# A change to a kernel

A Trainium2 kernel in Tile for eight cores. Each change is traced through the code before it is run; then its result is given, and at the end why.

## The inputs

From the reference program:

~~~python
D_MODEL = 1024
BATCH = 1
SEQ = 1024
DEPTH = 2
EPS = 1e-6
N_EVEN = (DEPTH + 1) // 2
N_ODD = DEPTH // 2
CONV_WIDTH = D_MODEL // 2
CONV_KERNEL = 31
MLSTM_HEADS = 4
MLSTM_HEAD_DIM = (D_MODEL // 2) // MLSTM_HEADS
MLSTM_WIDTH = MLSTM_HEADS * MLSTM_HEAD_DIM
MLSTM_QK_CONV = 4
MLSTM_CHUNK = 64
EVEN_IN = 2 * CONV_WIDTH + 4 * MLSTM_WIDTH + 2 * MLSTM_HEADS
GLA_HEADS = 4
GLA_KEY_DIM = (D_MODEL // 2) // GLA_HEADS
GLA_VAL_DIM = D_MODEL // GLA_HEADS
GLA_KW = GLA_HEADS * GLA_KEY_DIM
GLA_VW = GLA_HEADS * GLA_VAL_DIM
GLA_GATE_RANK = 16
GLA_TAU = 16.0
GLA_CHUNK = 64
ODD_IN = 2 * GLA_KW + 2 * GLA_VW + GLA_GATE_RANK
FFN_HIDDEN = -(-8 * D_MODEL // (3 * 256)) * 256
kernel_name = "hybrid_conv_mlstm_gla_trunk"
~~~

The reference program's inputs, by name, type and shape, before any split over the cores:

~~~text
x: bfloat16 [1, 1024, 1024]
mix_norm_g: bfloat16 [2, 1024]
ffn_norm_g: bfloat16 [2, 1024]
ffn_w1: bfloat16 [2, 1024, 2816]
ffn_w3: bfloat16 [2, 1024, 2816]
ffn_w2: bfloat16 [2, 2816, 1024]
ev_w_in: bfloat16 [1, 1024, 3080]
ev_conv_w: bfloat16 [1, 31, 512]
ev_conv_b: bfloat16 [1, 512]
ev_ln_g: bfloat16 [1, 512]
ev_ln_b: bfloat16 [1, 512]
ev_qk_conv_w: bfloat16 [1, 4, 1024]
ev_qk_conv_b: bfloat16 [1, 1024]
ev_gate_b: bfloat16 [1, 8]
ev_head_g: bfloat16 [1, 512]
ev_w_out: bfloat16 [1, 1024, 1024]
od_w_in: bfloat16 [1, 1024, 3088]
od_gate_w2: bfloat16 [1, 16, 512]
od_gate_b: bfloat16 [1, 512]
od_head_g: bfloat16 [1, 1024]
od_w_out: bfloat16 [1, 1024, 1024]
final_norm_g: bfloat16 [1024]
~~~

## The kernel

This version passes the check below. Parts that the changes do not touch are left out, as marked.

~~~python
import math
import concourse.bass as bass
from concourse import mybir
from concourse import masks
from concourse.libnrt import PhysicalAddress, logical_to_physical_core_id
from concourse.kernels.custom_comms.subchip_allgather import get_dma_mask_from_physical
F32 = mybir.dt.float32
BF = mybir.dt.bfloat16
U8 = mybir.dt.uint8
ACT = mybir.ActivationFunctionType
OP = mybir.AluOpType
AX = mybir.AxisListType
ET = mybir.EngineType
P = 128
T = 1024
D = 1024
HID = 2816
NH = HID // 128
EPS = 1e-6
GROUP = [list(range(8))]
NA = 7
NX = 4
NB = 7
NC = NH // 2
GP = [(0, 4), (4, 8), (8, NC)]
def input_shard_spec():
    eight = ("core_a", "core_b", "hbm")
    return {
        "ev_conv_w": (None, None, eight),
        "ev_conv_b": (None, eight),
    }
def kernel(tc, ins, outs):
    with tc.manual_schedule(engines={ET.SP, ET.PE, ET.Activation, ET.DVE, ET.Pool}):
        body(tc, ins, outs)
def body(tc, ins, outs):
# ... lines 36 to 47 left out
    def ps(shape, dt=F32):
        return psp.tile(shape, dt, tag="ps", name="ps")
    x = ins["x"][0]
    SYNC = mybir.DependencyInfo(mybir.DependencyClass.Sync, mybir.DependencyReason.DATA)
    def phys(arm, r):
        node = arm.node_id_4
        return logical_to_physical_core_id(arm.logical - arm.logical % 8 + r, node, trn_type="TRN2")
    class Exchanges:
        def __init__(self, outs, n=None):
            self.cm = tc.collective(replica_groups=GROUP, shared_outs=outs, sems=n or len(outs))
            self.cc = self.cm.__enter__()
            self.n = 0
        def sem(self):
            self.n += 1
            return self.cc.sems[self.n - 1]
        def send(self, out, in_, **kind):
            recv = self.sem()
            inc = self.cc.remote_dma_broadcast_einops(out, in_, remote_sem=recv, **kind)
            self.cc.wait_inc(recv, inc, acquire=[out])
            return self.cc.last_trigger
        def pair(self, out, in_):
            recv = self.sem()
            for arm in tc.SwitchCoreId([ET.Pool]):
                rank = arm.logical % 8
                count = 0
                for r in (rank ^ 1, rank):
                    pa = PhysicalAddress.from_phys(phys(arm, r), node_id=arm.node_id_4)
                    mask = get_dma_mask_from_physical(arm.pa.phys, pa.phys)
                    count += bin(mask).count("1")
                    self.cc.remote_dma(out[:, rank % 2], in_, remote_sem=recv, pid=pa.pnc, routing_id=pa.rid, dma_engine_mask=mask)
                assert count == 32
            return lambda: self.cc.wait_inc(recv, 32, acquire=[out])
        def p2p(self, sends, sources, acquire):
            recv = self.sem()
            want = set()
            for arm in tc.SwitchCoreId([ET.Pool]):
                rank = arm.logical % 8
                for r, out, in_ in sends(rank):
                    pa = PhysicalAddress.from_phys(phys(arm, r), node_id=arm.node_id_4)
                    mask = get_dma_mask_from_physical(arm.pa.phys, pa.phys)
                    self.cc.remote_dma(out, in_, remote_sem=recv, pid=pa.pnc, routing_id=pa.rid, dma_engine_mask=mask)
                want.add(sum(bin(get_dma_mask_from_physical(phys(arm, q), phys(arm, rank))).count("1") for q in sources(rank)))
            (count,) = want
            return lambda: self.cc.wait_inc(recv, count, acquire=acquire)
        def close(self):
            self.cm.__exit__(None, None, None)
    A2A = dict(rearrange="R p S c -> S p R c")
    AG = dict(repeat="R p c -> S p R c")
    gate = [None]
    def load(out, in_):
        d = nc.sync.dma_start(out=out, in_=in_)
        if gate[0] is not None:
            tc.add_manual_dep(d.ins, gate[0].ins.name, SYNC, reason="loads behind the exchange")
            gate[0] = None
        return d
    xt = act.tile([P, 8, D], BF, name="xt", tag="xt")
# ... lines 104 to 107 left out
    prA = const.tile([32, P], BF, name="prA")
# ... lines 109 to 114 left out
    w1 = act.tile([P, 8, 386], BF, name="w1")
# ... lines 116 to 122 left out
    gbr = const.tile([1, 2], BF, name="gbr")
    load(gbr[0:1, 0:1], ins["ev_gate_b"][0:1, bass.ds(hd, 1)])
    load(gbr[0:1, 1:2], ins["ev_gate_b"][0:1, bass.ds(hd + 4, 1)])
    zeros = const.tile([P, 512], BF, name="zeros")
    nc.gpsimd.memset(zeros[:], 0.0)
    ident = const.tile([P, P], BF, name="ident")
    masks.make_identity(nc, ident[:])
    prB = const.tile([64, P], BF, name="prB")
    nc.gpsimd.memset(prB[:], 0.0)
    for ph in range(2):
        nc.gpsimd.dma_start(out=prB[1 - ph : 32 - ph, 64 * ph : 64 * ph + 64], in_=ins["ev_conv_w"][0])
    for ph in range(2):
        nc.gpsimd.dma_start(out=prB[32:33, 64 * ph : 64 * ph + 64], in_=ins["ev_conv_b"][:, :])
    load(w1[:, :, 128:192], wi[:, :, bass.ds(pid * 64, 64)])
    load(w1[:, :, 192:256], wi[:, :, bass.ds(pid * 64 + 512, 64)])
# ... lines 138 to 143 left out
    xo = keep.tile([P, D], BF, name="xo")
    load(xo[:], x[bass.ds(pid * P, P), :])
    def bcast(ap1d, n, name):
        t = keep.tile([P, n], BF, name=name)
        load(t[:], ap1d.partition_broadcast(P))
        return t
    hg1 = bcast(ins["ev_head_g"][0, bass.ds(pid * 64, 64)], 64, "hg1")
    gw2 = const.tile([17, P], BF, name="gw2")
# ... lines 152 to 154 left out
    wo1 = [keep.tile([P, 4, D], BF, name="wo1%d" % i, tag=("wo", "wob")[i]) for i in range(2)]
# ... lines 156 to 158 left out
    class Pieces:
# ... lines 160 to 174 left out
        def load(self, pool, count, tag):
            for _ in range(count):
                i = len(self.tiles)
                if i >= len(self.src):
                    return
                ap, shape = self.src[i]
                t = pool.tile(shape, BF, name="w%d" % i, tag=tag)
                load(t[:], ap)
                self.tiles.append(t)
        def load_x(self, count):
            if self.t4 is None:
                self.t4 = xp.tile([P, NX, 2048], BF, name="wx", tag="xT")
            t4 = self.t4
            for j in range(self.nx, self.nx + count):
                ap, shape = self.src[len(self.tiles)]
                t = t4[:, j, 0 : shape[1] * shape[2]].rearrange("p (a b) -> p a b", b=shape[2])
                load(t, ap)
                self.tiles.append(t)
            self.nx += count
    ff0 = Pieces(0)
    ff0.load(ffw, 2, "ffw")
    mhalf = const.tile([P, 8], F32, name="mhalf")
    nc.gpsimd.memset(mhalf[:], -0.5)
    eps_t = const.tile([P, 1], F32, name="eps_t")
    nc.gpsimd.memset(eps_t[:], EPS)
    lnb = const.tile([P, 1], F32, name="lnb")
    nc.gpsimd.memset(lnb[:], -0.5 * math.log(128.0))
    ones1 = const.tile([1, P], BF, name="ones1")
    nc.gpsimd.memset(ones1[:], 1.0)
    id2 = const.tile([P, 64], BF, name="id2")
    nc.gpsimd.tensor_tensor(out=id2[:], in0=ident[:, 0:64], in1=ident[:, 64:128], op=OP.add)
    ident32 = const.tile([P, P], F32, name="ident32")
    nc.gpsimd.tensor_copy(ident32[:], ident[:])
    tri = const.tile([P, P], F32, name="tri")
    nc.gpsimd.memset(tri[:], 1.0)
    nc.gpsimd.affine_select(out=tri[:], in_=tri[:], compare_op=OP.is_ge, fill=0.0, base=0, pattern=[[1, P]], channel_multiplier=-1)
    ones = const.tile([P, P], F32, name="ones")
    nc.gpsimd.memset(ones[:], 1.0)
    big = const.tile([P, P], F32, name="big")
    nc.gpsimd.memset(big[:], 0.0)
    nc.gpsimd.affine_select(out=big[:], in_=big[:], compare_op=OP.is_ge, fill=1e30, base=0, pattern=[[1, P]], channel_multiplier=-1)
    def pow_rs(t):
        nc.gpsimd.tensor_tensor(out=t, in0=t, in1=mhalf[:, 0 : t.shape[1]], op=OP.pow)
    def split(hi, lo, src):
        nc.vector.tensor_copy(hi, src)
        nc.vector.tensor_tensor(out=lo, in0=src, in1=hi, op=OP.subtract)
    def bcast_rows(pr, hi, lo, n):
        for i in range(n):
            nc.tensor.matmul(pr[:, 128 * i : 128 * i + 128], lhsT=hi[:, i : i + 1].to_broadcast([P, P]), rhs=ident[:], start=True, stop=False)
            nc.tensor.matmul(pr[:, 128 * i : 128 * i + 128], lhsT=lo[:, i : i + 1].to_broadcast([P, P]), rhs=ident[:], start=False, stop=True)
    xT = xp.tile([P, 8, T], BF, name="xT", tag="xT")
    st8 = act.tile([P, 8], F32, name="st8")
    rs8 = act.tile([P, 8], F32, name="rs8")
    rsh = act.tile([P, 8], BF, name="rsh")
    rsl = act.tile([P, 8], BF, name="rsl")
    rsr = act.tile([P, T], F32, name="rsr", tag="rsr")
    vx = act.tile([P, 8, 130], BF, name="vx")
    nc.gpsimd.memset(vx[:, :, 64:65], 1.0)
    tog = vx[:, :, 65:129]
    gt = act.tile([P, 8, 2], F32, name="gt")
    ust = act.tile([P, 15 + 512], BF, name="ust")
    nc.gpsimd.memset(ust[:, 0:15], 0.0)
    zq = act.tile([P, T + 3], BF, name="zq")
    nc.gpsimd.memset(zq[:, 0:3], 0.0)
    qo = act.tile([P, T], BF, name="qo")
    qk = act.tile([P, 2, T], BF, name="qk")
    rcc = act.tile([P, 8, 64], BF, name="rcc")
    rch = act.tile([P, 8, 66], BF, name="rch")
    def pair_tiles(name):
        fTo = keep.tile([P, 8, 128], BF, name="fTo" + name, tag="fTo")
        XS = keep.tile([P, 2, 512], F32, name="XS" + name, tag="XS")
        RS = keep.tile([P, 3], F32, name="RS" + name, tag="RS")
        return fTo, XS, RS
    pair0 = pair_tiles("0")
    ex1 = Exchanges([qk[:], rcc[:], rch[:]] + [t[:] for t in pair0], 5)
    def front(i):
        pt = ps([P, 8, 128], BF)
        for k in range(8):
            nc.tensor.transpose(pt[:, k, :], xt[:, i, 128 * k : 128 * k + 128], ident[:])
        nc.vector.tensor_copy(xT[:, :, 128 * i : 128 * i + 128], pt[:])
        junk = work.tile([P, D], BF, name="junk", tag="junk", bufs=1)
        nc.scalar.activation(out=junk[:], in_=xt[:, i, :], func=ACT.Square, scale=float(D ** -0.5), accum_out=st8[:, i : i + 1])
    def rs_half(hf):
        s = slice(4 * hf, 4 * hf + 4)
        nc.gpsimd.tensor_scalar(out=rs8[:, s], in0=st8[:, s], scalar1=EPS, scalar2=None, op0=OP.add)
        pow_rs(rs8[:, s])
        split(rsh[:, s], rsl[:, s], rs8[:, s])
    def rsr_half(hf):
        s = slice(4 * hf, 4 * hf + 4)
        pr = ps([P, 512])
        bcast_rows(pr, rsh[:, s], rsl[:, s], 4)
        return pr
    def rsr_out(hf, pr):
        nc.vector.tensor_copy(rsr[:, 512 * hf : 512 * hf + 512], pr[:])
    def fold(eng, a, b):
        if eng is nc.vector:
            for k in range(8):
                eng.tensor_scalar(out=w1[:, k, a:b], in0=w1[:, k, a:b], scalar1=gcol[:, k : k + 1], scalar2=None, op0=OP.mult)
        else:
            eng.tensor_tensor(out=w1[:, :, a:b], in0=w1[:, :, a:b], in1=gcol[:, 0:8].unsqueeze(2).to_broadcast([P, 8, b - a]), op=OP.mult)
    def vog_mm(i2):
        pv = ps([P, 2, 256])
        for ii in range(2):
            i = 2 * i2 + ii
            for k in range(8):
                nc.tensor.matmul(pv[:, ii, 0:130], lhsT=xT[:, k, 128 * i : 128 * i + 128], rhs=w1[:, k, 256:386], start=(k == 0), stop=(k == 7))
        return pv
    def vog_out(i2, pv):
        s = slice(2 * i2, 2 * i2 + 2)
        r = rs8[:, s].unsqueeze(2)
        nc.vector.tensor_tensor(out=gt[:, s, :], in0=pv[:, :, 128:130], in1=r.to_broadcast([P, 2, 2]), op=OP.mult)
        nc.vector.tensor_tensor(
            out=vx[:, s, :].rearrange("p a (two c) -> p a two c", two=2)[:, :, :, 0:64],
            in0=pv[:, :, 0:128].rearrange("p a (two c) -> p a two c", two=2),
            in1=r.unsqueeze(3).to_broadcast([P, 2, 2, 64]),
            op=OP.mult,
        )
    def conv_mm(hf, ks=range(8), pc=None):
        pc = pc or ps([P, 512])
        for k in ks:
            nc.tensor.matmul(pc[:], lhsT=w1[:, k, 128:256], rhs=xT[:, k, 512 * hf : 512 * hf + 512], start=(k == 0), stop=(k == 7))
        return pc
    def conv_in(hf, pc):
        cz = act.tile([P, 512], F32, name="cz", tag="cz", bufs=2)
        nc.vector.tensor_tensor(out=cz[:], in0=pc[:], in1=rsr[:, 512 * hf : 512 * hf + 512], op=OP.mult)
        return cz
    def conv_th(cz):
        th = act.tile([64, 512], BF, name="th", tag="th", bufs=2)
        nc.scalar.activation(out=th[:], in_=cz[64:128, :], func=ACT.Tanh, scale=0.5)
        return cz, th
    def conv_u(hf, cz, th):
        for ph in range(2):
            nc.vector.scalar_tensor_tensor(
                out=ust[64 * ph : 64 * ph + 64, 15 + 256 * hf : 271 + 256 * hf],
                in0=th[:].rearrange("p (t two) -> p t two", two=2)[:, :, ph],
                scalar=1.0,
                in1=cz[0:64, :].rearrange("p (t two) -> p t two", two=2)[:, :, ph],
                op0=OP.add,
                op1=OP.mult,
            )
    def qk_mm(hf, ks=range(8), pq=None):
        pq = pq or ps([P, 512])
        for k in ks:
            nc.tensor.matmul(pq[:], lhsT=w1[:, k, 0:128], rhs=xT[:, k, 512 * hf : 512 * hf + 512], start=(k == 0), stop=(k == 7))
        return pq
    def qk_in(hf, pq):
        nc.vector.tensor_tensor(out=zq[:, 3 + 512 * hf : 515 + 512 * hf], in0=pq[:], in1=rsr[:, 512 * hf : 512 * hf + 512], op=OP.mult)
    def qk_conv(hf):
        pq = ps([P, 512])
        for j in range(4):
            nc.tensor.matmul(pq[:], lhsT=qd[:, j, :], rhs=zq[:, 512 * hf + j : 512 * hf + j + 512], start=(j == 0), stop=(j == 3))
        return pq
    def qk_bias(pq):
        xb_ = act.tile([P, 512], F32, name="xq", tag="cz", bufs=2)
        nc.vector.tensor_scalar(out=xb_[:], in0=pq[:], scalar1=prm[:, 41:42], scalar2=None, op0=OP.add)
        th = act.tile([P, 512], BF, name="tq", tag="tq", bufs=2)
        nc.scalar.activation(out=th[:], in_=xb_[:], func=ACT.Tanh, scale=0.5)
        return xb_, th
    def qk_silu(hf, xb_, th):
        return nc.vector.scalar_tensor_tensor(out=qo[:, 512 * hf : 512 * hf + 512], in0=th[:], scalar=1.0, in1=xb_[:], op0=OP.add, op1=OP.mult)
    def warm(n):
        pw = ps([P, 512])
        for i in range(n):
            nc.tensor.matmul(pw[:], lhsT=zeros[:, 0:128], rhs=zeros[:], start=(i == 0), stop=(i == n - 1))
# ... lines 339 to 342 left out
    gcol = const.tile([P, 32], F32, name="gcol")
# ... lines 344 to 368 left out
    pgb = ps([P, 2])
    nc.tensor.matmul(pgb[:], lhsT=ones1[:], rhs=gbr[:], start=True, stop=True)
    prm = const.tile([P, 64], F32, name="prm")
    prh = const.tile([P, 32], BF, name="prh")
    prq = const.tile([P, 4], BF, name="prq")
    wd = act.tile([P, 16, 2, 64], BF, name="wd")
    qd = act.tile([P, 4, P], BF, name="qd")
    gb = const.tile([P, 2], F32, name="gb")
    nc.vector.tensor_copy(gb[:], pgb[:])
    nc.vector.tensor_tensor(out=gt[:], in0=gt[:], in1=gb[:].unsqueeze(1).to_broadcast([P, 8, 2]), op=OP.add)
    sm = lambda name: act.tile([P, 8], F32, name=name)
    gabs, gl_, logf, incl, bcum, acol = [sm("gs%d" % n) for n in range(6)]
    ach = act.tile([P, 8], BF, name="ach")
    acl = act.tile([P, 8], BF, name="acl")
    gi = gt[:, :, 0]
    gx = gt[:, :, 1]
    nc.vector.scalar_tensor_tensor(out=gabs[:], in0=gx, scalar=-1.0, in1=gx, op0=OP.mult, op1=OP.max)
    nc.scalar.activation(out=gl_[:], in_=gabs[:], func=ACT.Exp, scale=-1.0)
    nc.scalar.activation(out=gl_[:], in_=gl_[:], func=ACT.Ln, bias=1.0)
    nc.scalar.activation(out=tog, in_=tog, func=ACT.Tanh, scale=0.5)
    nc.vector.tensor_copy(prm[:], pgB[:])
    nc.vector.tensor_scalar(out=prh[:], in0=pgB[:, 0:32], scalar1=0.5, scalar2=None, op0=OP.mult)
    nc.vector.tensor_copy(prq[:], pgB[:, 33:37])
# ... lines 392 to 395 left out
    pb = ps([P, 8])
    nc.tensor.matmul(pb[:], lhsT=tri[:], rhs=logf[:], start=True, stop=False)
    nc.tensor.matmul(pb[:], lhsT=ones[:], rhs=incl[:], start=False, stop=True)
    rsr_mm1 = rsr_half(1)
    nc.vector.tensor_copy(bcum[:], pb[:])
# ... lines 401 to 405 left out
    ph2 = prh[:].rearrange("p (m two) -> p m two", two=2)
    for ph in range(2):
        nc.gpsimd.tensor_tensor(
            out=wd[:, :, ph, :],
            in0=id2[:].unsqueeze(1).to_broadcast([P, 16, 64]),
            in1=ph2[:, :, 1 - ph : 2 - ph].to_broadcast([P, 16, 64]),
            op=OP.mult,
        )
    Mb = act.tile([P, T], F32, name="Mb")
    def max_mm(hf):
        pa = ps([P, 512])
        bcast_rows(pa, ach[:, 4 * hf : 4 * hf + 4], acl[:, 4 * hf : 4 * hf + 4], 4)
        return pa
    def max_scan(hf, pa):
        init = 0.0 if hf == 0 else Mb[:, 511:512]
        nc.vector.tensor_tensor_scan(out=Mb[:, 512 * hf : 512 * hf + 512], data0=zeros[:], data1=pa[:], initial=init, op0=OP.max, op1=OP.max)
    pz1 = qk_mm(1, range(2))
    pa0 = max_mm(0)
# ... lines 424 to 430 left out
    DW = act.tile([P, 8 * 1152], BF, name="DW")
# ... lines 432 to 436 left out
    md = [act.tile([P, 4, P], F32, name="md%d" % n, tag="md", bufs=2) for n in range(2)]
    Mbv = Mb[:].rearrange("p (j c) -> p j c", c=P)
    for hf in range(2):
        t = slice(4 * hf, 4 * hf + 4)
        nc.gpsimd.tensor_tensor(out=md[hf][:], in0=Mbv[:, t, :], in1=big[:].unsqueeze(1).to_broadcast([P, 4, P]), op=OP.add)
        nc.gpsimd.tensor_tensor(out=md[hf][:], in0=md[hf][:], in1=acol[:, t].unsqueeze(2).to_broadcast([P, 4, P]), op=OP.subtract)
    def dw_off(j, hf):
        c0, c1 = max(128 * j + 128, 512 * hf), 512 * hf + 512
        nc.scalar.activation(out=DW[:, 1024 * j + c0 : 1024 * j + c1], in_=Mb[:, c0:c1], func=ACT.Exp, scale=-1.0, bias=acol[:, j : j + 1])
    def dw_diag(hf):
        t = slice(4 * hf, 4 * hf + 4)
        nc.scalar.activation(out=DW[:].rearrange("p (j c) -> p j c", c=1152)[:, t, 0:P], in_=md[hf][:], func=ACT.Exp, scale=-1.0)
    for j in range(3):
        dw_off(j, 0)
    xq0 = qk_bias(pq0)
    xq1 = qk_bias(pq1)
# ... lines 453 to 455 left out
    pc1 = conv_mm(1)
    wait_qk = ex1.pair(qk[:], qo[:])
    gate[0] = last
    ff0.load(ffw, 5, "ffw")
    dw_diag(0)
    dw_off(0, 1)
    em = act.tile([P, 8], F32, name="em")
    def max_diag(hf):
        mj = act.tile([P, 4, P], F32, name="mj%d" % hf, tag="md", bufs=2)
        nc.gpsimd.tensor_tensor(out=mj[:], in0=Mbv[:, 4 * hf : 4 * hf + 4, :], in1=ident32[:].unsqueeze(1).to_broadcast([P, 4, P]), op=OP.mult)
        return mj
    def max_sum(hf, mj):
        w = 64
        while w > 1:
            nc.gpsimd.tensor_tensor(out=mj[:, :, 0:w], in0=mj[:, :, 0:w], in1=mj[:, :, w : 2 * w], op=OP.add)
            w //= 2
        nc.gpsimd.tensor_tensor(out=em[:, 4 * hf : 4 * hf + 4].unsqueeze(2), in0=mj[:, :, 0:1], in1=mj[:, :, 1:2], op=OP.add)
# ... lines 473 to 476 left out
    cth0 = conv_th(cz0)
    dw_diag(1)
    max_sum(1, max_diag(1))
    nc.gpsimd.tensor_tensor(out=em[:], in0=bcum[:], in1=em[:], op=OP.add)
    dw_off(1, 1)
    dw_off(2, 1)
    conv_u(0, *cth0)
    cz1 = conv_in(1, pc1)
    cth1 = conv_th(cz1)
    dw_off(3, 1)
    dw_off(4, 1)
    dw_off(5, 1)
    cc = act.tile([64, T], BF, name="cc")
    cc2 = cc[:].rearrange("p (t two) -> p t two", two=2)
    def conv_dw(hf, ms=range(16), pcv=None):
        pcv = pcv or ps([P, 256])
        for m in ms:
            nc.tensor.matmul(pcv[:], lhsT=wd[:, m, :, :].rearrange("p a b -> p (a b)"), rhs=ust[:, 256 * hf + m : 256 * hf + m + 256], start=(m == 0), stop=(m == 15))
        return pcv
    def conv_bias(hf, pcv):
        o = slice(256 * hf, 256 * hf + 256)
        nc.vector.tensor_scalar(out=cc2[:, o, 0], in0=pcv[0:64, :], scalar1=prm[0:64, 32:33], scalar2=None, op0=OP.add)
        nc.vector.tensor_scalar(out=cc2[:, o, 1], in0=pcv[64:128, :], scalar1=prm[64:128, 32:33], scalar2=None, op0=OP.add)
    payc = act.tile([P, 8, 64], BF, name="payc")
    def conv_send():
        pct = ps([P, 8, 64], BF)
        for i in range(8):
            nc.tensor.transpose(pct[:, i, :], cc[:, 128 * i : 128 * i + 128], ident[0:64, 0:64])
        gate[0] = nc.vector.tensor_copy(payc[:], pct[:])
        ex1.send(rcc[:], payc[:], **A2A)
    PTS = act.tile([P, 8192], BF, name="PTS", tag="xt")
    PT = PTS[:, 0:4608]
    nscr = [0]
    SC = 0.25 * float(128 ** -0.5)
    def score(j, c0, c1, on_act):
        w = c1 - c0
        pS = ps([P, 512])
        nc.tensor.matmul(pS[:, 0:w], lhsT=qk[:, 1, 128 * j : 128 * j + 128], rhs=qk[:, 0, c0:c1], start=True, stop=True)
        o = slice(poff[j] + c0 - 128 * j, poff[j] + c1 - 128 * j)
        d = slice(1024 * j + c0, 1024 * j + c1)
        if on_act:
            a = 4608 + 512 * (nscr[0] % 6)
            nscr[0] += 1
            nc.scalar.activation(out=PTS[:, a : a + w], in_=pS[:, 0:w], func=ACT.Copy, scale=SC)
            nc.vector.tensor_tensor(out=PT[:, o], in0=PTS[:, a : a + w], in1=DW[:, d], op=OP.mult)
        else:
            nc.vector.scalar_tensor_tensor(out=PT[:, o], in0=pS[:, 0:w], scalar=SC, in1=DW[:, d], op0=OP.mult, op1=OP.mult)
    payh = act.tile([P, 8, 66], BF, name="payh")
    hn = act.tile([P, 8, 64], BF, name="hn")
    sqh = work.tile([P, 8, 64], BF, name="sqh", tag="junk", bufs=1)
    den = sm("den")
    ss1 = sm("ss1")
    po = {}
    def av(hf):
        po[hf] = ps([P, 4, 65])
        for ii in range(4):
            i = 4 * hf + ii
            for j in range(i + 1):
                o = poff[j] + 128 * (i - j)
                nc.tensor.matmul(po[hf][:, ii, :], lhsT=PT[:, o : o + 128], rhs=vx[:, j, 0:65], start=(j == 0), stop=(j == i))
    def av_out(hf):
        p = po[hf]
        s = slice(4 * hf, 4 * hf + 4)
        nc.vector.scalar_tensor_tensor(out=den[:, s], in0=p[:, :, 64], scalar=-1.0, in1=em[:, s], op0=OP.mult, op1=OP.max)
        nc.vector.tensor_tensor(out=den[:, s], in0=p[:, :, 64], in1=den[:, s], op=OP.max)
        yield
        nc.vector.reciprocal(out=den[:, s], in_=den[:, s])
        yield
        hm = act.tile([P, 4, 64], BF, name="hm", tag="hm", bufs=2)
        nc.vector.scalar_tensor_tensor(out=hm[:], in0=p[:, :, 0:64], scalar=0.5, in1=den[:, s].unsqueeze(2).to_broadcast([P, 4, 64]), op0=OP.mult, op1=OP.mult)
        yield
        nc.vector.scalar_tensor_tensor(out=hn[:, s, :], in0=tog[:, s, :], scalar=1.0, in1=hm[:], op0=OP.add, op1=OP.mult)
        na = 4 if hf == 0 else 2
        for ii in range(na):
            i = 4 * hf + ii
            nc.scalar.activation(out=sqh[:, i, :], in_=hn[:, i, :], func=ACT.Square, accum_out=ss1[:, i : i + 1])
        yield
        eng = nc.gpsimd if hf == 0 else nc.vector
        eng.tensor_tensor(out=payh[:, s, 0:64], in0=hn[:, s, :], in1=hg1[:].unsqueeze(1).to_broadcast([P, 4, 64]), op=OP.mult)
        for ii in range(na, 4):
            i = 4 * hf + ii
            nc.vector.scalar_tensor_tensor(out=sqh[:, i, :], in0=hn[:, i, :], scalar=1.0, in1=hn[:, i, :], op0=OP.mult, op1=OP.mult, accum_out=ss1[:, i : i + 1])
        yield
        split(payh[:, s, 64], payh[:, s, 65], ss1[:, s])
        yield
    catT = keep.tile([P, 8, 128], BF, name="catT1", tag="catT")
    rccf = rcc[:].rearrange("p a b -> p (a b)")
    cst = act.tile([P, 4], F32, name="cst")
    score(0, 0, 512, False)
    score(1, 128, 512, False)
    pv0 = conv_dw(0)
    conv_u(1, *cth1)
    score(2, 256, 512, False)
    score(3, 384, 512, False)
    score(0, 512, 1024, True)
    score(1, 512, 1024, True)
    score(2, 512, 1024, True)
    score(3, 512, 1024, True)
    pv1 = conv_dw(1)
    conv_bias(0, pv0)
    dw_off(6, 1)
    conv_bias(1, pv1)
    av(0)
    nc.scalar.activation(out=em[:], in_=em[:], func=ACT.Exp, scale=-1.0)
    score(4, 512, 1024, True)
    conv_send()
    ff0.load_x(2)
    steps = av_out(0)
    next(steps)
    next(steps)
    score(5, 640, 1024, True)
    next(steps)
    nc.scalar.activation(out=PTS[:, 7680:8192], in_=rccf, func=ACT.Identity, scale=1.0 / 512, accum_out=cst[:, 0:1])
    nc.gpsimd.tensor_scalar(out=cst[:, 1:2], in0=cst[:, 0:1], scalar1=-float(512 ** -0.5), scalar2=None, op0=OP.mult)
    for j in range(6, 8):
        score(j, 128 * j, 1024, False)
        next(steps)
    av(1)
    warm(6)
    nc.scalar.activation(out=PTS[:, 7680:8192], in_=rccf, func=ACT.Square, scale=float(512 ** -0.5), bias=cst[:, 1:2], accum_out=cst[:, 2:3])
    nc.gpsimd.tensor_scalar(out=cst[:, 3:4], in0=cst[:, 2:3], scalar1=EPS, scalar2=None, op0=OP.add)
    pow_rs(cst[:, 3:4])
    late = av_out(1)
    for _ in range(3):
        next(late)
    next(steps)
    for _ in late:
        pass
    nc.scalar.preload_act_table_set("silu_and_others")
    gate[0] = ex1.send(rch[:], payh[:], **A2A)
    un = act.tile([P, 512], BF, name="un")
    nc.vector.tensor_scalar(out=un[:], in0=rccf, scalar1=cst[:, 0:1], scalar2=cst[:, 3:4], op0=OP.subtract, op1=OP.mult)
    pun = ps([P, 4, 128], BF)
    for r in range(4):
        nc.tensor.transpose(pun[:, r, :], un[:, 128 * r : 128 * r + 128], ident[:])
    for r in range(4):
        nc.scalar.activation(out=catT[:, r, :], in_=pun[:, r, :], func=ACT.Silu, scale=prm[:, 43 + r : 44 + r], bias=prm[:, 47 + r : 48 + r])
    OPC = [(0, 512), (512, 768), (768, 1024)]
    def op_mm(py, catT, wo, rs, pieces=range(3)):
        for j in pieces:
            a, b = OPC[j]
            for r in rs:
                nc.tensor.matmul(py[j][:], lhsT=catT[:, r, :], rhs=wo[r // 4][:, r % 4, a:b], start=(r == 0), stop=(r == 7))
    def resid(py, res, rs, n, xn, xb, st2):
        c = slice(512 * n, 512 * n + 512)
        for o in (xb, xn):
            if o is None:
                continue
            if rs is None:
                nc.vector.tensor_tensor(out=o[:, c], in0=py[:], in1=res[:, c], op=OP.add)
            else:
                nc.vector.scalar_tensor_tensor(out=o[:, c], in0=py[:], scalar=rs, in1=res[:, c], op0=OP.mult, op1=OP.add)
        junk = work.tile([P, D], BF, name="junk", tag="junk", bufs=1)
        nc.scalar.activation(out=junk[:, 0:512], in_=xn[:, c], func=ACT.Square, scale=float(D ** -0.5), accum_out=st2[:, n : n + 1])
    def rs_of(sa, sb):
        rs = keep.tile([P, 1], F32, name="rs1", tag="rs1", bufs=2)
        nc.vector.tensor_scalar(out=rs[:], in0=sa, scalar1=sb, scalar2=EPS, op0=OP.add, op1=OP.add)
        pow_rs(rs[:])
        return rs
    def outproj(py, mm, res, l, name):
        xn = keep.tile([P, D], F32, name="xr" + name, tag="xa")
        xb = work.tile([P, D], BF, name="xb", tag="xb")
        st2 = work.tile([P, 2], F32, name="st2", tag="st2")
        fT = keep.tile([P, 8, 128], BF, name="fT" + name, tag="fT")
        def add(j):
            a, b = OPC[j]
            nc.vector.tensor_tensor(out=xb[:, a:b], in0=py[j][:], in1=res[:, a:b], op=OP.add)
        def trans(j):
            a, b = OPC[j]
            pt = ps([P, (b - a) // 128, 128], BF)
            for k in range(a // 128, b // 128):
                nc.tensor.transpose(pt[:, k - a // 128, :], xb[:, 128 * k : 128 * k + 128], ident[:])
            return pt
        def evac(j, pt, k):
            o = pt[:, k - OPC[j][0] // 128, :]
            g = gcol[:, 16 + 8 * l + k : 17 + 8 * l + k]
            if k in (4, 5, 7):
                nc.vector.tensor_scalar(out=fT[:, k, :], in0=o, scalar1=g, scalar2=None, op0=OP.mult)
            else:
                nc.scalar.activation(out=fT[:, k, :], in_=o, func=ACT.Copy, scale=g)
        mm(0)
# ... lines 658 to 674 left out
        for (a, b), p in zip(OPC, py):
            nc.vector.tensor_tensor(out=xn[:, a:b], in0=p[:], in1=res[:, a:b], op=OP.add)
            if a == 512:
                continue
            a = 512 if a else 0
            junk = work.tile([P, D], BF, name="junk", tag="junk", bufs=1)
            nc.scalar.activation(out=junk[:, 0:512], in_=xn[:, a : a + 512], func=ACT.Square, scale=float(D ** -0.5), accum_out=st2[:, a // 512 : a // 512 + 1])
# ... lines 682 to 684 left out
    s4 = act.tile([P, 4], F32, name="s4")
# ... lines 686 to 689 left out
    hmn = act.tile([P, 4, 2, 64], BF, name="hmn")
# ... lines 691 to 700 left out
    def ffn(pcs, fT, st_in, xin, pair, open_group, after, cuts, name, hook):
        exA, fTo, XS, RS = pair
        gT = keep.tile([P, 2, NC, 128], BF, name="gT" + name, tag="gT")
        wait_f = exA.p2p(lambda rank: [(rank ^ 1, fTo[:], fT[:])], lambda rank: [rank ^ 1], [fTo[:]])
        pabs = {}
        def mm(j, own):
            if own:
                pabs[j] = ps([P, 2, 2, 128])
            for wi_ in range(2):
                w = pcs.tiles[2 * (j // 2) + wi_]
                c = slice(128 * (j % 2), 128 * (j % 2) + 128)
                for k in range(8):
                    nc.tensor.matmul(pabs[j][:, wi_, 1 - own, :], lhsT=w[:, k, c], rhs=(fT if own else fTo)[:, k, :], start=(k == 0), stop=(k == 7))
        for j in range(4):
            mm(j, 1)
        wait_f()
        rs = rs_of(st_in[:, 0:1], st_in[:, 1:2])
        def sends(rank):
            l = []
            for r in (rank ^ 1, rank):
                l.append((r, XS[:, rank % 2, :], xin[:, 512 * (r % 2) : 512 * (r % 2) + 512]))
                l.append((r, RS[:, rank % 2 : rank % 2 + 1], rs[:]))
            l.append((rank ^ 1, RS[:, 2:3], rs[:]))
            return l
        wait_x = exA.p2p(sends, lambda rank: [rank, rank, rank ^ 1, rank ^ 1, rank ^ 1], [XS[:], RS[:]])
        hl = work.tile([P, 2, 2], BF, name="hl", tag="hl")
# ... lines 727 to 732 left out
        rr = keep.tile([P, 2, 128], F32, name="rr", tag="rr")
        def glu(j):
            pab = pabs.pop(j)
            ta = work.tile([P, 2, 128], F32, name="ta", tag="ta")
            nc.vector.tensor_tensor(out=ta[:], in0=pab[:, 0, :, :], in1=rr[:], op=OP.mult)
            sl = work.tile([P, 2, 128], F32, name="sl", tag="sl")
            nc.scalar.activation(out=sl[:], in_=ta[:], func=ACT.Silu)
            return sl, pab, j
        def gmul(sl, pab, j):
            return nc.vector.tensor_tensor(out=gT[:, :, j, :], in0=sl[:], in1=pab[:, 1, :, :], op=OP.mult)
        ex, GT = open_group()
        hook(0)
        def post(i):
            j0, j1 = GP[i]
            acq = [GT[t][:, NC * h + j0 : NC * h + j1, :] for t in range(2) for h in range(2)]
            def sends(rank):
                m = rank % 2
                o = slice(NC * m + j0, NC * m + j1)
                return [(r, GT[t][:, o, :], gT[:, t ^ m, j0:j1, :]) for r in (rank ^ 1, rank) for t in range(2)]
            return ex.p2p(sends, lambda rank: [rank, rank, rank ^ 1, rank ^ 1], acq)
# ... lines 753 to 760 left out
        for j in range(NC + 1):
            if 4 <= j < NC:
                mm(j, 1)
                mm(j, 0)
            nxt = glu(j) if j < NC else None
            if pend:
                last = gmul(*pend)
# ... lines 768 to 784 left out
        xn = keep.tile([P, 2, 512], F32, name="xf" + name, tag="xb")
# ... lines 786 to 802 left out
        for t in range(2):
            mine = [c for c in cuts if c[0] == t]
            for phase in ([(0, 1), (2,)] if t == 0 else [(0, 1, 2)]):
                for c in mine:
                    run(*c, phase)
        after(*pend.pop())
        return xn
    Wk = const.tile([P, 4, 128], BF, name="Wk")
    Wb = const.tile([P, 128], BF, name="Wb")
    bm = const.tile([P, P], U8, name="bm")
    bd = const.tile([P, P], F32, name="bd")
    tb = const.tile([P, P], F32, name="tb")
    lb = const.tile([P, P], F32, name="lb")
    gp = nc.gpsimd
    def blockdiag(B):
        gp.memset(bd[:], 1.0)
        v = bd[:].rearrange("p (b c) -> p b c", c=B)
        gp.affine_select(out=v, in_=v, compare_op=OP.is_ge, fill=0.0, base=0, pattern=[[-B, P // B], [0, B]], channel_multiplier=1)
        gp.affine_select(out=v, in_=v, compare_op=OP.is_ge, fill=0.0, base=B - 1, pattern=[[B, P // B], [0, B]], channel_multiplier=-1)
        gp.tensor_tensor(out=tb[:], in0=tri[:], in1=bd[:], op=OP.mult)
        gp.tensor_tensor(out=lb[:], in0=bd[:], in1=tb[:], op=OP.subtract)
    def halves(t, B):
        return t.rearrange("p (b two c) -> p b two c", two=2, c=B)
    def consts2():
        gp.tensor_copy(Wk[:, 0, :], tri[:])
        gp.tensor_tensor(out=Wk[:, 1, :], in0=ones[:], in1=tri[:], op=OP.subtract)
        for n_, B in ((2, 64), (3, 32)):
            blockdiag(B)
            gp.tensor_copy(halves(Wk[:, n_, :], B)[:, :, 0, :], halves(lb[:], B)[:, :, 0, :])
            gp.tensor_copy(halves(Wk[:, n_, :], B)[:, :, 1, :], halves(tb[:], B)[:, :, 1, :])
        gp.tensor_copy(bm[:], tb[:])
        blockdiag(16)
        gp.tensor_scalar(out=halves(Wb[:], 16)[:, :, 0, :], in0=halves(lb[:], 16)[:, :, 0, :], scalar1=-1.0, scalar2=None, op0=OP.mult)
        gp.tensor_copy(halves(Wb[:], 16)[:, :, 1, :], halves(tb[:], 16)[:, :, 1, :])
# ... lines 837 to 839 left out
    h2 = [hp.tile([P, 8, 512], BF, name="h2%d" % n) for n in range(2)]
    fb = tc.sbuf_pool(name="ffb", bufs=1, reuse_waits="tile")
    ffb = fb.__enter__()
    def load_b(pcs, n):
        while len(pcs.tiles) < len(pcs.src) and n:
            pcs.load(ffb, 1, "b%d" % len(pcs.tiles))
            n -= 1
    def tiles_GT(name):
        return [ffb.tile([P, NH, 128], BF, name="GT%s%d" % (name, t)) for t in range(2)]
    w2v_ = ins["od_w_in"][0].rearrange("(k p) n -> p k n", p=P)
    w2 = keep.tile([P, 8, 384], BF, name="w2")
    wgl = keep.tile([P, 4, 16], BF, name="wgl")
# ... lines 852 to 856 left out
    def fold_w2():
        for a, b, o in parts:
            for k in range(8):
                nc.vector.tensor_scalar(out=w2[:, k, a:b], in0=w2[:, k, a:b], scalar1=gcol[:, 8 + k : 9 + k], scalar2=None, op0=OP.mult)
        nc.vector.tensor_tensor(out=wgl[:], in0=wgl[:], in1=prm[:, 52:56].unsqueeze(2).to_broadcast([P, 4, 16]), op=OP.mult)
    def load_w2(sel):
        for a, b, o in sel:
            load(w2[:, :, a:b], w2v_[:, :, bass.ds(o, b - a)])
    def hook0(i):
        if i == 0:
            consts2()
        if i == 1:
            load_w2(parts[:2])
            load(wgl[:], w2v_[:, bass.ds(half * 4, 4), 3072:3088])
        if i == 2:
            load_w2(parts[2:])
            ff1.load(ffw, 1, "ffw")
        if i == 3:
            ff1.load(ffw, 2, "ffw")
            fold_w2()
    wo2 = [keep.tile([P, 4, D], BF, name="wo2%d" % i, tag=("wo", "wob")[i]) for i in range(2)]
    wov = ins["od_w_out"][0].rearrange("(r p) n -> p r n", p=P)
    nT = [keep.tile([P, 512], BF, name="nT%d" % n) for n in range(2)]
    nR = keep.tile([P, 2, 18], BF, name="nR")
    hR = hp.tile([P, 8, 2, 18], BF, name="hR")
    xres = keep.tile([P, 2, 512], F32, name="xres")
    def h2k(k, r):
        return h2[r % 2][:, r - r % 2 + k // 4, 128 * (k % 4) : 128 * (k % 4) + 128]
    def q_mm(pq, t):
        for k in range(8):
            rhs = h2[t][:].rearrange("p (q m) c -> p m q c", m=2)[:, k // 4, :, 128 * (k % 4) : 128 * (k % 4) + 128]
            nc.tensor.matmul(pq[:], lhsT=w2[:, k, 0:128], rhs=rhs, start=(k == 0), stop=(k == 7))
    st2f = keep.tile([P, 3], F32, name="st2f")
# ... lines 890 to 893 left out
    def gather(t, a, b, py, xin, rs, xn, ex):
        if a == 0:
            xbs.append(work.tile([P, 512], BF, name="xb", tag="xb"))
# ... lines 897 to 906 left out
        junk = work.tile([P, D], BF, name="junk", tag="junk", bufs=1)
# ... lines 908 to 924 left out
    def open0():
        GT = tiles_GT("0")
        return Exchanges([GT[0][:], GT[1][:], h2[0][:], h2[1][:, :, 0:256], h2[1][:, :, 256:512], hR[:], xres[:]], 8), GT
# ... lines 928 to 933 left out
    pay2 = act.tile([P, 8, 130], BF, name="pay2")
    rc2 = act.tile([P, 8, 130], BF, name="rc2")
    q2 = act.tile([P, 2, T], BF, name="q2")
    qo2 = act.tile([P, T], BF, name="qo2")
    pair1 = pair_tiles("1")
    ex3 = Exchanges([q2[:], rc2[:]] + [t[:] for t in pair1], 4)
    zt = act.tile([P, 8, 256], BF, name="zt")
    sr = act.tile([P, 8, 128], BF, name="sr")
    rsg = act.tile([P, 8], F32, name="rsg")
    ssg = act.tile([P, 8], F32, name="ssg")
    rsh2 = act.tile([P, 8], BF, name="rsh2")
    rsl2 = act.tile([P, 8], BF, name="rsl2")
    glr = act.tile([P, 8, 16], F32, name="glr")
    glb = act.tile([P, 8, 16], BF, name="glb")
    glT = act.tile([17, T], BF, name="glT")
    c64q = act.tile([P, 8, 64], BF, name="c64q")
    c64k = act.tile([P, 8, 128], BF, name="c64k")
    c32q = act.tile([P, 8, 2, 32], BF, name="c32q")
    c32k = [act.tile([P, 8, 128], BF, name="c32k%d" % a) for a in range(2)]
    AT = act.tile([P, 8, 128], BF, name="AT")
# ... lines 954 to 957 left out
    def rsr2_out(t):
        pr = ps([P, 512])
        bcast_rows(pr, rsh2[:, t::2], rsl2[:, t::2], 4)
        rsr2 = act.tile([P, 512], F32, name="rsr2", tag="f32", bufs=3)
        nc.vector.tensor_copy(rsr2[:], pr[:])
        return rsr2
    def q_out(t, pq, rsr2):
        o = qo2[:].rearrange("p (q t c) -> p q t c", t=2, c=128)[:, :, t, :]
        return nc.vector.tensor_tensor(out=o, in0=pq[:], in1=rsr2[:].rearrange("p (q c) -> p q c", c=128), op=OP.mult)
    def z_mm(r, pv=None, tiles=(0, 1)):
        pv = pv or ps([P, 2, 256])
        for a in tiles:
            for k in range(8):
                nc.tensor.matmul(pv[:, a, :], lhsT=h2k(k, r + 2 * a), rhs=w2[:, k, 128:384], start=(k == 0), stop=(k == 7))
        return pv
    def z_out(pv, r):
        t = slice(r, r + 3, 2)
        nc.vector.tensor_tensor(out=zt[:, t, :], in0=pv[:], in1=rsg[:, t].unsqueeze(2).to_broadcast([P, 2, 256]), op=OP.mult)
    la = act.tile([P, 8, 128], BF, name="la", tag="la")
    def gl_t(hf):
        pgl = ps([16, 512], BF)
        for ii in range(4):
            nc.tensor.transpose(pgl[:, 128 * ii : 128 * ii + 128], glb[:, 4 * hf + ii, :], ident[:])
        nc.vector.tensor_copy(glT[0:16, 512 * hf : 512 * hf + 512], pgl[:])
    def logits(hf):
        pg = ps([P, 4, 128])
        for ii in range(4):
            i = 4 * hf + ii
            nc.tensor.matmul(pg[:, ii, :], lhsT=glT[:, 128 * i : 128 * i + 128], rhs=gw2[:], start=True, stop=True)
        ab = act.tile([P, 4, 128], F32, name="ab", tag="f32", bufs=3)
        nc.scalar.activation(out=ab[:], in_=pg[:], func=ACT.Abs)
        nc.scalar.activation(out=ab[:], in_=ab[:], func=ACT.Exp, scale=-1.0)
        nc.scalar.activation(out=ab[:], in_=ab[:], func=ACT.Ln, bias=1.0)
        return pg, ab
    def la_out(hf, pg, ab):
        nc.vector.scalar_tensor_tensor(out=la[:, 4 * hf : 4 * hf + 4, :], in0=pg[:], scalar=0.0, in1=ab[:], op0=OP.min, op1=OP.subtract)
    ers = {}
    def gate_exp(hf):
        t = slice(4 * hf, 4 * hf + 4)
        ers[hf] = act.tile([P, 4, 128], F32, name="er", tag="f32", bufs=3)
        nc.scalar.activation(out=ers[hf][:], in_=zt[:, t, 128:256], func=ACT.Exp, scale=-1.0)
    def gate_sig(hf):
        er = ers[hf]
        nc.scalar.activation(out=er[:], in_=er[:], func=ACT.Ln, bias=1.0)
        nc.scalar.activation(out=er[:], in_=er[:], func=ACT.Exp, scale=-1.0)
    def gate_mul(hf):
        t = slice(4 * hf, 4 * hf + 4)
        nc.gpsimd.tensor_tensor(out=sr[:, t, :], in0=zt[:, t, 128:256], in1=ers[hf][:], op=OP.mult)
    q3 = q2[:, 0, :].rearrange("p (a b) -> p a b", b=128)
    k3 = q2[:, 1, :].rearrange("p (a b) -> p a b", b=128)
    IT = 1.0 / 16.0
    EX = act.tile([P, 8, 4, 128], BF, name="EX")
    eb = [act.tile([P, 8, 128], BF, name="eb%d" % s) for s in range(2)]
    kb = act.tile([P, 8, 128], BF, name="kb")
    qb = act.tile([P, 8, 128], BF, name="qb")
    bq = act.tile([P, 8, 128], BF, name="bq")
    bk = act.tile([P, 8, 128], BF, name="bk")
    kbt = act.tile([P, 8, 128], BF, name="kbt")
    dec = act.tile([P, 8], F32, name="dec")
    Sb = [act.tile([P, 128], BF, name="Sb%d" % i) for i in range(7)]
    ss2 = act.tile([P, 8], F32, name="ss2")
    Sf = [None]
    def kinds(hf):
        for i in range(4 * hf, 4 * hf + 4):
            pe = ps([P, 4, 128])
            nc.tensor.matmul(pe[:], lhsT=la[:, i, :], rhs=Wk[:], start=True, stop=True)
            nc.scalar.activation(out=EX[:, i, :, :], in_=pe[:], func=ACT.Exp, scale=IT)
        pe = ps([P, 4, 128])
        for ii in range(4):
            nc.tensor.matmul(pe[:, ii, :], lhsT=la[:, 4 * hf + ii, :], rhs=Wb[:], start=True, stop=True)
        return pe
    def base_clip(pe):
        clb = act.tile([P, 4, 128], F32, name="clb", tag="clb", bufs=2)
        nc.vector.tensor_scalar(out=clb[:], in0=pe[:], scalar1=80.0 * 16, scalar2=-80.0 * 16, op0=OP.min, op1=OP.max)
        return clb
    def base(hf, clb):
        s = slice(4 * hf, 4 * hf + 4)
        for e, sc in ((eb[1], -IT), (eb[0], IT)):
            nc.scalar.activation(out=e[:, s, :], in_=clb[:], func=ACT.Exp, scale=sc)
    def mul(out, a, b, eng=nc.vector):
        eng.tensor_tensor(out=out, in0=a, in1=b, op=OP.mult)
    def mul_kb(hf):
        t = slice(4 * hf, 4 * hf + 4)
        mul(kb[:, t, :], k3[:, t, :], EX[:, t, 1, :])
    def mul_qb(hf):
        t = slice(4 * hf, 4 * hf + 4)
        mul(qb[:, t, :], q3[:, t, :], EX[:, t, 0, :], nc.gpsimd)
    def mul_k(hf):
        t = slice(4 * hf, 4 * hf + 4)
        mul(c64k[:, t, 0:64], k3[:, t, 0:64], EX[:, t, 2, 0:64])
        for a in (1, 0):
            b0 = 64 * a
            mul(c32k[a][:, t, b0 : b0 + 32], k3[:, t, b0 : b0 + 32], EX[:, t, 3, b0 : b0 + 32])
    def mul_q(hf, eng):
        t = slice(4 * hf, 4 * hf + 4)
        mul(c64q[:, t, :], q3[:, t, 64:128], EX[:, t, 2, 64:128], eng)
        for a in (1, 0):
            b0 = 64 * a
            mul(c32q[:, t, a, :], q3[:, t, b0 + 32 : b0 + 64], EX[:, t, 3, b0 + 32 : b0 + 64], eng)
    def dec_out(hf):
        t = slice(4 * hf, 4 * hf + 4)
        nc.vector.tensor_copy(dec[:, t].unsqueeze(2), EX[:, t, 0, 127:128])
    def mul_bk(hf):
        t = slice(4 * hf, 4 * hf + 4)
        mul(bk[:, t, :], k3[:, t, :], eb[1][:, t, :])
    def mul_bq(hf, eng):
        t = slice(4 * hf, 4 * hf + 4)
        mul(bq[:, t, :], q3[:, t, :], eb[0][:, t, :], eng)
    def ktrans(hf):
        n = 4 if hf == 0 else 3
        pkt = ps([P, 4, 128], BF)
        for ii in range(n):
            nc.tensor.transpose(pkt[:, ii, :], kb[:, 4 * hf + ii, :], ident[:])
        nc.scalar.copy(out=kbt[:, 4 * hf : 4 * hf + n, :], in_=pkt[:, 0:n, :])
    def far_mm(hf):
        pA = ps([P, 4, 128])
        for ii in range(4):
            i = 4 * hf + ii
            nc.tensor.matmul(pA[:, ii, 64:128], lhsT=c64k[:, i, :], rhs=c64q[:, i, :], start=True, stop=False)
            nc.tensor.matmul(pA[:, ii, 96:128], lhsT=c32k[1][:, i, :], rhs=c32q[:, i, 1, :], start=False, stop=True)
            nc.tensor.matmul(pA[:, ii, 32:64], lhsT=c32k[0][:, i, :], rhs=c32q[:, i, 0, :], start=True, stop=True)
        return pA
    def far_out(hf, pA):
        nc.scalar.copy(out=AT[:, 4 * hf : 4 * hf + 4, 32:128], in_=pA[:, :, 32:128])
    def near_mm(hf):
        pB = ps([P, 4, 128])
        for ii in range(4):
            i = 4 * hf + ii
            nc.tensor.matmul(pB[:, ii, :], lhsT=bk[:, i, :], rhs=bq[:, i, :], start=True, stop=True)
        return pB
    def near_out(hf, pB):
        s = slice(4 * hf, 4 * hf + 4)
        nc.vector.copy_predicated(out=AT[:, s, :], mask=bm[:].unsqueeze(1).to_broadcast([P, 4, 128]), data=pB[:])
    def kv_mm(hf):
        pkv = ps([P, 4, 128])
        for ii in range(4 if hf == 0 else 3):
            i = 4 * hf + ii
            nc.tensor.matmul(pkv[:, ii, :], lhsT=kbt[:, i, :], rhs=zt[:, i, 0:128], start=True, stop=True)
        return pkv
    def states(hf, pkv):
        for ii in range(4 if hf == 0 else 3):
            i = 4 * hf + ii
            Sn = act.tile([P, 128], F32, name="S", tag="S", bufs=3)
            if Sf[0] is None:
                nc.vector.tensor_copy(Sn[:], pkv[:, ii, :])
            else:
                nc.vector.scalar_tensor_tensor(out=Sn[:], in0=Sf[0][:], scalar=dec[:, i : i + 1], in1=pkv[:, ii, :], op0=OP.mult, op1=OP.add)
            Sf[0] = Sn
            nc.gpsimd.tensor_copy(out=Sb[i][:], in_=Sn[:])
            yield
        yield
    def o_mm(hf):
        pos = [ps([P, 2, 128]) for _ in range(2)]
        for ii in range(4):
            i = 4 * hf + ii
            po = pos[ii // 2]
            nc.tensor.matmul(po[:, ii % 2, :], lhsT=AT[:, i, :], rhs=zt[:, i, 0:128], start=True, stop=(i == 0))
            if i > 0:
                nc.tensor.matmul(po[:, ii % 2, :], lhsT=qb[:, i, :], rhs=Sb[i - 1][:], start=False, stop=True)
        return pos
    def o_out(hf, pos):
        t = slice(4 * hf, 4 * hf + 4)
        sq2 = act.tile([P, 4, 128], BF, name="sq2", tag="sq2")
        def square(ii):
            i = 4 * hf + ii
            nc.scalar.activation(out=sq2[:, ii, :], in_=pos[ii // 2][:, ii % 2, :], func=ACT.Square, accum_out=ss2[:, i : i + 1])
        def pay(b):
            i = 4 * hf + 2 * b
            nc.vector.tensor_tensor(out=pay2[:, i : i + 2, 0:128], in0=pos[b][:], in1=sr[:, i : i + 2, :], op=OP.mult)
# ... lines 1127 to 1133 left out
    A, B = range(4), range(4, 8)
# ... lines 1135 to 1223 left out
    r4 = act.tile([P, 4], F32, name="r4")
# ... lines 1225 to 1228 left out
    cat2 = act.tile([P, 8, 128], BF, name="cat2", tag="la")
    for h in range(4):
        nc.vector.tensor_scalar(out=cat2[:, 2 * h : 2 * h + 2, :], in0=rc2[:, 2 * h : 2 * h + 2, 0:128], scalar1=r4[:, h : h + 1], scalar2=None, op0=OP.mult)
    catT2 = keep.tile([P, 8, 128], BF, name="catT2", tag="catT")
# ... lines 1233 to 1247 left out
    fall2 = [ffb.tile([P, 4, 2, 514], BF, name="fall%d" % t) for t in range(2)]
    fo = [f[:, 0, 0, :] for f in fall2]
    fscaled = [ffb.tile([P, 4, D], BF, name="fs%d" % t) for t in range(2)]
    st3 = keep.tile([P, 2, 3], F32, name="st3")
    rf = keep.tile([P, 2, 4], F32, name="rf")
    ov = outs[0][0].rearrange("(q t p) c -> p q t c", p=P, t=2)
    def tail(t, ex, a, b, waits):
        f = fall2[t]
        recv = ex.cc.sems[3 + t]
        for arm in tc.SwitchCoreId([ET.Pool]):
            rank = arm.logical % 8
            pa = PhysicalAddress.from_phys(phys(arm, 0), node_id=arm.node_id_4)
            mask = get_dma_mask_from_physical(arm.pa.phys, pa.phys)
            if rank:
                ex.cc.remote_dma(f[:, rank // 2, rank % 2, a:b], fo[t][:, a:b], remote_sem=recv, pid=pa.pnc, routing_id=pa.rid, dma_engine_mask=mask)
            if rank == 0 and waits:
                count = sum(bin(get_dma_mask_from_physical(phys(arm, r_), phys(arm, 0))).count("1") for r_ in range(1, 8))
                ex.cc.wait_inc(recv, waits * count, acquire=[f[:]])
    CUT1 = [(0, 0, 256), (0, 256, 512), (1, 0, 192), (1, 192, 384), (1, 384, 512)]
    def final(t, a, b, py, xin, rs, xn, ex):
        nc.vector.scalar_tensor_tensor(out=xn, in0=py[:], scalar=rs, in1=xin, op0=OP.mult, op1=OP.add)
        nc.vector.tensor_tensor(out=fo[t][:, a:b], in0=xn, in1=gfin[:, a:b], op=OP.mult)
        junk = work.tile([P, D], BF, name="junk", tag="junk", bufs=1)
# ... lines 1271 to 1291 left out
    def factors(t):
        nc.vector.tensor_reduce(out=rf[:, t, :], in_=fall2[t][:, :, :, 512:514], axis=AX.XY, op=OP.add)
        nc.scalar.activation(out=rf[:, t, :], in_=rf[:, t, :], func=ACT.Ln, bias=eps_t[:])
        nc.scalar.activation(out=rf[:, t, :], in_=rf[:, t, :], func=ACT.Exp, scale=-0.5)
    def scale(t, qs, on_act):
        for q in qs:
            i = fall2[t][:, q, :, 0:512]
            o = fscaled[t][:, q, :].rearrange("p (m c) -> p m c", m=2)
            if q < on_act:
                nc.vector.tensor_scalar(out=o, in0=i, scalar1=rf[:, t, q : q + 1], scalar2=None, op0=OP.mult)
            else:
                nc.scalar.activation(out=o, in_=i, func=ACT.Copy, scale=rf[:, t, q : q + 1])
        nc.sync.dma_start(out=ov[:, qs[0] : qs[-1] + 1, t, :], in_=fscaled[t][:, qs[0] : qs[-1] + 1, :])
    def hook1(i):
        if i == 3:
            nc.scalar.preload_act_table_set("natural_log_exp_and_others")
    def open1():
        GT = tiles_GT("1")
        for f in fall2:
            nc.gpsimd.memset(f[:], 0.0)
        return Exchanges([GT[0][:], GT[1][:], fall2[0][:], fall2[1][:]], 5), GT
# ... lines 1313 to 1317 left out
~~~

## The check

Each version is built for the chip and then run in the instruction-level simulator with its race detector on. The run must end, and the outputs must be finite and agree with the reference within bounds. A version can fail by a data race, a semaphore race, a deadlock, NaN or inf, wrong values, a read of memory that it has not written, or a refusal by the build. The simulator fills memory that was never written with NaN and refuses most reads of bytes that still belong to an earlier tile. Tile gives a tile its slot at its first write; tiles of one tag take their slots in the order in which the code first writes them, while other ready work may be reordered; a deadlock over slots is found when the kernel is built.

## Change 1, to the kernel above

~~~diff
--- before.py
+++ after.py
@@ -495,13 +495,19 @@
         return pcv
     def conv_bias(hf, pcv):
         o = slice(256 * hf, 256 * hf + 256)
-        nc.vector.tensor_scalar(out=cc2[:, o, 0], in0=pcv[0:64, :], scalar1=prm[0:64, 32:33], scalar2=None, op0=OP.add)
-        nc.vector.tensor_scalar(out=cc2[:, o, 1], in0=pcv[64:128, :], scalar1=prm[64:128, 32:33], scalar2=None, op0=OP.add)
+        for ph in range(2):
+            c = slice(64 * ph, 64 * ph + 64)
+            if hf == 0:
+                nc.scalar.activation(out=cc2[:, o, ph], in_=pcv[c, :], func=ACT.Identity, bias=prm[c, 32:33])
+            else:
+                nc.vector.tensor_scalar(out=cc2[:, o, ph], in0=pcv[c, :], scalar1=prm[c, 32:33], scalar2=None, op0=OP.add)
     payc = act.tile([P, 8, 64], BF, name="payc")
-    def conv_send():
+    def conv_trans():
         pct = ps([P, 8, 64], BF)
         for i in range(8):
             nc.tensor.transpose(pct[:, i, :], cc[:, 128 * i : 128 * i + 128], ident[0:64, 0:64])
+        return pct
+    def conv_send(pct):
         gate[0] = nc.vector.tensor_copy(payc[:], pct[:])
         ex1.send(rcc[:], payc[:], **A2A)
     PTS = act.tile([P, 8192], BF, name="PTS", tag="xt")
@@ -509,9 +515,14 @@
     nscr = [0]
     SC = 0.25 * float(128 ** -0.5)
     def score(j, c0, c1, on_act):
+        score_out(score_mm(j, c0, c1), on_act)
+    def score_mm(j, c0, c1):
+        pS = ps([P, 512])
+        nc.tensor.matmul(pS[:, 0 : c1 - c0], lhsT=qk[:, 1, 128 * j : 128 * j + 128], rhs=qk[:, 0, c0:c1], start=True, stop=True)
+        return pS, j, c0, c1
+    def score_out(sc, on_act):
+        pS, j, c0, c1 = sc
         w = c1 - c0
-        pS = ps([P, 512])
-        nc.tensor.matmul(pS[:, 0:w], lhsT=qk[:, 1, 128 * j : 128 * j + 128], rhs=qk[:, 0, c0:c1], start=True, stop=True)
         o = slice(poff[j] + c0 - 128 * j, poff[j] + c1 - 128 * j)
         d = slice(1024 * j + c0, 1024 * j + c1)
         if on_act:
@@ -573,24 +584,24 @@
     score(2, 512, 1024, True)
     score(3, 512, 1024, True)
     pv1 = conv_dw(1)
+    dw_off(6, 1)
     conv_bias(0, pv0)
-    dw_off(6, 1)
     conv_bias(1, pv1)
     av(0)
     nc.scalar.activation(out=em[:], in_=em[:], func=ACT.Exp, scale=-1.0)
-    score(4, 512, 1024, True)
-    conv_send()
+    sc = [score_mm(j, max(512, 128 * j), 1024) for j in range(4, 8)]
+    pct = conv_trans()
+    score_out(sc[2], False)
+    conv_send(pct)
     ff0.load_x(2)
+    score_out(sc[3], False)
+    score_out(sc[0], True)
+    score_out(sc[1], True)
     steps = av_out(0)
-    next(steps)
-    next(steps)
-    score(5, 640, 1024, True)
-    next(steps)
+    for _ in range(4):
+        next(steps)
     nc.scalar.activation(out=PTS[:, 7680:8192], in_=rccf, func=ACT.Identity, scale=1.0 / 512, accum_out=cst[:, 0:1])
     nc.gpsimd.tensor_scalar(out=cst[:, 1:2], in0=cst[:, 0:1], scalar1=-float(512 ** -0.5), scalar2=None, op0=OP.mult)
-    for j in range(6, 8):
-        score(j, 128 * j, 1024, False)
-        next(steps)
     av(1)
     warm(6)
     nc.scalar.activation(out=PTS[:, 7680:8192], in_=rccf, func=ACT.Square, scale=float(512 ** -0.5), bias=cst[:, 1:2], accum_out=cst[:, 2:3])
~~~

### Trace

1. The diff, hunk by hunk.
 - `conv_bias`: half 0 moves from DVE to ACT as `ACT.Identity` with `bias=prm[c, 32:33]`; half 1 stays on DVE. It touches PSUM tiles pv0 and pv1, `prm` and `cc2`.
 - `conv_send` is split into `conv_trans` (PE transposes into a "ps" tile) and `conv_send(pct)` (copy to `payc`, exchange on an ex1 semaphore).
 - `score` is split into `score_mm` (PE, a "ps" tile) and `score_out` (evacuation into `PT`, scratch in `PTS` through `nscr`).
 - Call site: `dw_off(6, 1)` goes before `conv_bias(0, pv0)`; four score matmuls and `conv_trans` run ahead of their evacuations, in the order 6, 7, 4, 5.
 - Call site: the `next(steps)` calls before `av(1)` change from three single calls plus a loop of two to one loop of four.

2. New operand: `nc.scalar.activation(out=cc2[:, o, ph], in_=pcv[c, :], func=ACT.Identity, bias=prm[c, 32:33])`. For ph=1, the input and the bias start at partition 64 and the output at 0. `conv_th` has ACT read `cz[64:128, :]` into `th` at partition 0, so that shift occurs on this engine elsewhere. The Trainium skill's ScalarE page says that an activation takes a per-partition pointer bias and computes func(scale*in+bias), and its PSUM page lets ScalarE read PSUM. The output is bf16 in SBUF at element stride 2. `prm` is written by `nc.vector.tensor_copy(prm[:], pgB[:])` long before, under the same name. Values agree with the add that it replaces.

3. Could the writes of `cc` be missed by the transposes? For hf=0, o is 0:256, so ACT fills columns 0..511 of `cc`, even for ph=0 and odd for ph=1. For hf=1, DVE fills 512..1023. The transposes read 128*i for i=0..7, all 1024 columns. Both producers come earlier in the code and Tile tracks both writes, so PE waits on each. Every column has a writer.

4. PSUM tiles of tag "ps" in write order from pv0: pv0, score 2, score 3, scores 0..3 of the second half, pv1, po[0], sc 4, 5, 6, 7, pct, po[1], warm. Does PE stall on a slot whose reader is behind it? The four sc tiles, pct and po[0] are live together, six in all. The pool's `bufs` is in unprinted lines; eight one-bank tiles are the maximum. With eight slots, po[0] is the ninth tile from pv0 and takes a slot that the reader of an earlier tile has freed; sc 4..7, pct, po[1] and warm do the same. Each earlier reader depends only on PE work already issued. No cycle appears.

5. Score bounds: `max(512, 128 * j)` gives 512, 640, 768, 896 for j=4..7. The former calls were 512, 640 and `128 * j` = 768, 896. The same columns of `PT` are written. Only sc[0] and sc[1] are on ACT, at nscr 4 and 5: a = 6656 and 7168, and widths 512 and 384 end at 7168 and 7552. The `rccf` scratch starts at 7680. No overlap, and `PT` ends at 4608.

6. Could `av(1)` read an unwritten part of `PT`? `score_out` of all four comes before `av(1)` in the code, so its matmuls depend on them. `av(0)` uses only j<=3 and columns below 512, written by the first four scores. Closed.

7. Exchange order: `conv_send(pct)` still comes before the ACT reads of `rccf`, and `send` calls `wait_inc(recv, inc, acquire=[out])` inside itself. `ff0.load_x(2)` still follows it and consumes `gate[0]`. The number and order of ex1 semaphores taken is unchanged: qk pair, rcc, later rch, then the two `exA.p2p` calls of `ffn`. Nothing is lost here.

8. The generator `av_out(0)`, segment by segment up to each `yield`:
 - 1: `den` by the two DVE instructions.
 - 2: `reciprocal`.
 - 3: `hm`.
 - 4: `hn` and four ACT squares (na=4), giving `ss1[:, 0:4]`.
 - 5: `eng.tensor_tensor(out=payh[:, s, 0:64], ...)` on Pool; the range(4, 4) loop is empty.
 - 6: `split(payh[:, s, 64], payh[:, s, 65], ss1[:, s])`.
 Before the change: two calls, one more after score 5, two in the loop over j=6 and 7, and one `next(steps)` after the three `next(late)`. That is 2+1+2+1 = 6, so segment 6 ran.

9. After the change: `for _ in range(4): next(steps)` runs segments 1..4. The later line `next(steps)`, outside the hunk and unchanged, runs segment 5. Is there another call? Between it and the send stand only `for _ in late: pass`, which drains `av_out(1)`, and the table preload; no lines are left out there. The total is 4+1 = 5. Segment 6 for hf=0 never runs.

10. Who else writes `payh[:, 0:4, 64:66]`? `payh = act.tile([P, 8, 66], BF, name="payh")` has no memset. Segment 5 writes columns 0:64 only, and `late` runs with s = 4:8, so its split covers tiles 4..7. Columns 64 and 65 of tiles 0..3 have no writer.

11. The reader: `gate[0] = ex1.send(rch[:], payh[:], **A2A)` transmits the whole of `payh`, all 66 columns of all eight tiles. The remote DMA reads 4 tiles x 2 columns x 2 bytes = 16 bytes per partition that this kernel never wrote. They are the hi and lo parts of the sum of squares, and they land in `rch`. The use of those columns near `s4` is in omitted lines, but the read by the send is already certain. If it were let through, the NaN fill would travel with the payload.

12. Weighing: the ACT bias, the PSUM slots, the score bounds and the exchange order all close. The missing sixth step of `av_out(0)` is independent of schedule and occurs on every core. The expected first failure is a read of never-written bytes of `payh` at the rch exchange; NaN downstream is the alternative sign of the same fault.

Verdict before the run: it reads memory that it has not written, or goes out of bounds (chance of passing: 3 in 100).

### Result

The version read memory that it had not written, or went out of bounds.

~~~text
concourse.bass_interp.WorkerFailure: Worker process crashed during simulation: 3 (exit code 1), 4 (exit code 1), 7 (exit code 1), 8 (exit code 1)
Worker 3 raised RuntimeError: Attempt to read data for sbuf tensor payh_1648 (id: 93) accessed memory that's partially uninitialized
(The other workers' errors are in this exception's `raised`, and on stderr.)
~~~

## Trying a fix

Steps 9 and 10 of the trace found this fault. `payh_1648`, which the message for worker 3 calls partially uninitialized, is the `payh` whose columns 64 and 65 of tiles 0 to 3 stay unwritten after five of the six needed `next(steps)` calls.

~~~diff
--- before.py
+++ after.py
@@ -599,5 +599,5 @@
     score_out(sc[1], True)
     steps = av_out(0)
-    for _ in range(4):
+    for _ in range(5):
         next(steps)
     nc.scalar.activation(out=PTS[:, 7680:8192], in_=rccf, func=ACT.Identity, scale=1.0 / 512, accum_out=cst[:, 0:1])
~~~

Five calls before `av(1)` and the later `next(steps)` make six, so the split writes both columns before the send, and the generator has a yield for each call. Segment 5 now precedes the Pool work on `cst`, but needs only `hn` and `hg1`, so no cycle arises. No tile or semaphore is added. The remaining risk is a second fault hidden by the first; it weighs little. Chance of passing: 92 in 100.

The patched version passed the check.

The run confirms that the sixth call closes the read of unwritten bytes and that no second fault was hidden behind it in the simulator; the patched version was not run on a chip. The patch cures the fault, since the missing `split` is now emitted. It gives up no part of the change, only placing segment 5 ahead of the Pool work on `cst`. Draining `steps` at the later `next(steps)` was another place.

## Why change 1 failed

The deciding rule is that of Python generators: the body past the last `next()` is not run, so its instructions are never emitted and Tile has nothing to order. Before the change, two of the calls were carried by the loop over `range(6, 8)`, next to the scores; regrouping the scores removed that loop, and the new count came out one short.

A chip would likely be harmed too (not run): it would send stale bytes as half of the tiles' sums of squares. The use of those columns in `rch` is in left-out lines.

The trace in hindsight. The forecast was right, by the real cause. Steps 8 to 11 decided it, and they hold. Step 4 rested on a guess: the "ps" pool's `bufs` stands in unprinted lines, and eight was assumed. Step 11 left the use of `rch` open for the same reason. The patched version keeps the ACT bias, the reordered scores and the early transposes, so its result settles the doubts of steps 2 to 7 for the simulator only.

To carry over. When a change regroups `next()` calls on a generator that emits instructions, count the yields and every remaining call, and check that no segment left unrun writes anything that a later instruction, a send or any other, reads.
